# A change to a kernel

A Trainium2 kernel in Tile. Each change is traced through the code before it is run; then its result is given, and at the end why.

## The inputs

From the reference program:

~~~python
D_MODEL = 2048
BATCH = 1
SEQ = 256
DEPTH = 2
N_MIXERS = 3
ROPE_THETA = 500000.0
ROPE_FRACTION = 4
Q_BLOCK = 128
NORM_EPS = 1e-6
ADA_CHUNKS = 6
FFN_HIDDEN = -(-8 * D_MODEL // (3 * 256)) * 256
DA_HEADS = D_MODEL // 128
DA_QK_DIM = 64
DA_V_DIM = 2 * DA_QK_DIM
DA_Q_COLS = DA_HEADS * 2 * DA_QK_DIM
DA_IN = 2 * DA_Q_COLS + DA_HEADS * DA_V_DIM
SSD_INNER = 2 * D_MODEL
SSD_HEAD_DIM = 64
SSD_HEADS = SSD_INNER // SSD_HEAD_DIM
SSD_GROUPS = 8
SSD_HPG = SSD_HEADS // SSD_GROUPS
SSD_STATE = 128
SSD_CONV = 4
SSD_CHUNK = 128
SSD_CONV_DIM = SSD_INNER + 2 * SSD_GROUPS * SSD_STATE
SSD_IN = SSD_INNER + SSD_CONV_DIM + SSD_HEADS
SA_HEADS = D_MODEL // 128
SA_KV_HEADS = 4
SA_HEAD_DIM = 128
SA_REP = SA_HEADS // SA_KV_HEADS
IDX_HEADS = 16
IDX_DIM = 64
TOPK_MAX = 256
SA_IN = SA_HEADS * SA_HEAD_DIM + 2 * SA_KV_HEADS * SA_HEAD_DIM + IDX_HEADS * IDX_DIM + IDX_DIM + IDX_HEADS
kernel_name = 'hybrid_diffattn_ssd_dsa_block'
~~~

The reference program's inputs, by name, type and shape:

~~~text
x: float32 [1, 256, 2048]
c: float32 [1, 2048]
positions: int32 [1, 256]
norm1_g: float32 [2, 2048]
norm2_g: float32 [2, 2048]
ada_w: float32 [2, 2048, 12288]
ada_b: float32 [2, 12288]
ffn_w_gate_up: float32 [2, 2048, 11264]
ffn_w_down: float32 [2, 5632, 2048]
da_w_in: float32 [1, 2048, 6144]
da_w_out: float32 [1, 2048, 2048]
da_q_norm_g: float32 [1, 64]
da_k_norm_g: float32 [1, 64]
da_lambda_q1: float32 [1, 64]
da_lambda_k1: float32 [1, 64]
da_lambda_q2: float32 [1, 64]
da_lambda_k2: float32 [1, 64]
da_subln_g: float32 [1, 128]
ssd_w_in: float32 [1, 2048, 10304]
ssd_conv_w: float32 [1, 4, 6144]
ssd_conv_b: float32 [1, 6144]
ssd_dt_bias: float32 [1, 64]
ssd_a_log: float32 [1, 64]
ssd_d_skip: float32 [1, 64]
ssd_norm_g: float32 [1, 4096]
ssd_w_out: float32 [1, 4096, 2048]
sa_w_in: float32 [0, 2048, 4176]
sa_w_out: float32 [0, 2048, 2048]
sa_q_norm_g: float32 [0, 128]
sa_k_norm_g: float32 [0, 128]
sa_idx_k_norm_g: float32 [0, 64]
~~~

## The kernel

This version passes the check below. Parts that the changes do not touch are left out, as marked.

~~~python
import math
from collections import deque
from contextlib import ExitStack
import concourse.bass as bass
import concourse.tile as tile
from concourse import mybir
from concourse.bass_isa import ReduceOp
from concourse.masks import make_identity
from concourse._compat import with_exitstack
F32 = mybir.dt.float32
F32R = mybir.dt.float32r
BF16 = mybir.dt.bfloat16
I32 = mybir.dt.int32
AF = mybir.ActivationFunctionType
ALU = mybir.AluOpType
AX = mybir.AxisListType
PSUM = bass.MemoryType.PSUM
D = 2048
T = 256
F = 5632
EPS = 1e-6
NEG = -1.0e30
INV_FREQ = [1.0, 0.1939227432012558, 0.03760603070259094, 0.007292664609849453,
            0.0014142135623842478, 0.00027424818836152554, 5.3182957344688475e-05,
            1.0313385246263351e-05]
LAMBDA_INIT = 0.8 - 0.6 * math.exp(-0.3 * 0)
RAW_BUFS = 7
W_BUFS = 4
RIPE = 1
PACE = 4
EPI = 3
ADA_UNITS = 140
PIECES = {
# ... lines 34 to 40 left out
GRANULES = [(0, 256), (256, 256), (512, 512), (1024, 512), (1536, 512)]
LAG = 2
class Laid:
    def __init__(self, ap, name, rows, layer=0):
        self.ap, self.pieces = ap, PIECES[name]
        self.at, n = {}, 0
        for col, w in self.pieces:
            self.at[col] = n, w
            n += w
        self.width = n
        self.base = layer * rows * n
    def unit(self, row, col, n):
        at, w = self.at[col]
        assert w == n and row % 256 == 0
        return bass.AP(tensor=self.ap.tensor, offset=self.ap.offset + self.base + row * self.width + 256 * at,
                       ap=[[2 * n, 128], [1, 2 * n]])
def lay(w, name):
    import numpy as np
    parts = []
    for m in w:
        blocks = [m[:, c:c + n].reshape(-1, 2, 128, n).transpose(0, 2, 1, 3).reshape(m.shape[0] // 256, -1)
                  for c, n in PIECES[name]]
        parts.append(np.concatenate(blocks, axis=1).reshape(-1))
    return np.ascontiguousarray(np.concatenate(parts)[None, :])
def lay_mods(w):
    import numpy as np
    parts = []
    for v, kt, n in ((0, 4, 256), (1, 4, 256), (2, 8, 128)):
        for f in range(v * D, v * D + D, n):
            parts.append(w[:, f:f + n].reshape(16 // kt, kt, 128, n).transpose(0, 2, 1, 3).reshape(-1))
    return np.ascontiguousarray(np.concatenate(parts)[None, :])
def two_pi_parts():
    r = 2.0 * math.pi
    c1 = math.floor(r * 512.0) / 512.0
    r -= c1
    c2 = math.floor(r * 2.0 ** 21) / 2.0 ** 21
    r -= c2
    c3 = math.floor(r * 2.0 ** 33) / 2.0 ** 33
    return c1, c2, c3, r - c3
@with_exitstack
def block_kernel(ctx: ExitStack, tc: tile.TileContext, x, c, positions, norm1_g, norm2_g, ada_w, ada_b,
# ... lines 82 to 92 left out
        def __init__(self, engine, key, cost):
            self.engine, self.key, self.cost = engine, key, cost
        def __getattr__(self, name):
            fn = getattr(self.engine, name)
            def issue(dst, *a, **k):
                load[self.key] += self.cost(dst, a, k)
                return fn(dst, *a, **k)
            return issue
    def columns(ap):
        n = 1
        for d in ap.shape[1:]:
            n *= d
        return n
    pe = Metered(pe, "pe", lambda d, a, k: columns(d) * (0.42 if a and a[0].dtype == F32R else 0.84) + 3)
    dve = Metered(dve, "dve", lambda d, a, k: columns(d) * 1.04 + 65)
    const = ctx.enter_context(tc.tile_pool(name="const", bufs=1))
    rawp = ctx.enter_context(tc.tile_pool(name="rawp", bufs=RAW_BUFS))
    wp = ctx.enter_context(tc.tile_pool(name="wp", bufs=W_BUFS))
    actp = ctx.enter_context(tc.tile_pool(name="actp", bufs=4))
    rowp = ctx.enter_context(tc.tile_pool(name="rowp", bufs=1))
    t2 = ctx.enter_context(tc.tile_pool(name="t2", bufs=4))
    sm = ctx.enter_context(tc.tile_pool(name="sm", bufs=16))
    psum = ctx.enter_context(tc.tile_pool(name="psum", bufs=4, space=PSUM))
    ctx.enter_context(tc.manual_schedule())
    def bank(tag):
        return psum.tile([128, 512], F32, tag=tag, name=tag, bufs={"mm": 4, "wk": 3, "po": 1}[tag])
    def tmp(name="tmp"):
        return t2.tile([128, 512], F32, tag="t2", name=name)
    def small(n, name="sm"):
        return sm.tile([128, 8], F32, tag="sm", name=name)[:, :n]
    def small128(name):
        return t2.tile([128, 512], F32, tag="t2", name=name)[:, :128]
    def bcast(ap1, n):
        return bass.AP(tensor=ap1.tensor, offset=ap1.offset, ap=[[0, 128], [1, n]])
# ... lines 127 to 131 left out
    ripe = deque()
    ada = {"rate": 0.0, "acc": 0.0}
    free = {"wk": 3, "po": 1, "epi": EPI, "e0": 3, "e1": 1, "on": 1}
    def take(what, n=1):
        while free[what] < n:
            yield
        free[what] -= n
    def give(what, n=1):
        free[what] += n
    active = []
    pending = deque()
    def start(gen):
        if next(gen, StopIteration) is not StopIteration:
            active.append(gen)
        return gen
    gap = {"n": 0}
    hurry = []
    def step_all():
        for g in list(active):
            if next(g, StopIteration) is StopIteration:
                active.remove(g)
        gap["n"] -= 1
        if pending and gap["n"] <= 0 and pending[0][0]():
            _, g, n = pending.popleft()
            gap["n"] = n
            if next(g, StopIteration) is not StopIteration:
                active.append(g)
    def room():
        if not ada.get("metered"):
            return True
        if max(load["dve"] + 1200.0 * len(ripe), load["dma"]) > load["pe"] + ada["metered"]:
            return False
        return True
    stream = deque()
    def tick():
# ... lines 167 to 172 left out
        for r in ripe:
            r[0] -= 1
        ada["acc"] = min(ada["acc"] + ada["rate"], 4.0)
        for k in ("dve", "dma"):
            load[k] = max(load[k], load["pe"] - 4000.0)
        while ada["acc"] >= 1.0 and jobs and room():
            jobs.popleft()()
            ada["acc"] -= 1.0
        if not jobs:
            ada["acc"] = 0.0
        step_all()
    def flush_jobs(left=0):
        while len(jobs) > left:
            jobs.popleft()()
            while ripe:
                ripe.popleft()[1]()
        while ripe:
            ripe.popleft()[1]()
    def flush_steps():
        while active or pending:
            step_all()
    def step_until(gen):
        while gen in active:
            step_all()
    def pop():
        kind, fn = fifo.popleft()
        if kind == "c":
            fn()
            return
        if waiting["u"] <= 1:
            low_parts()
        done = fn()
        waiting[kind] -= 1 if done is None else done
        if kind == "u":
            tick()
    def flush():
        low_parts()
        while fifo:
            pop()
    def call(fn):
        fifo.append(("c", fn))
    def split_unit(w, row, col, n, p=wp):
        raw = rawp.tile([128, 2, 512], F32, tag="raw", name="raw")
        load["dma"] += 1270.0
        sp.dma_start(raw.rearrange("p a n -> p (a n)")[:, :2 * n], w.unit(row, col, n))
        raw = raw.rearrange("p a n -> p (a n)")[:, :2 * n].rearrange("p (a n) -> p a n", n=n)
        wh = p.tile([128, 2, 512], F32R, tag="wh", name="wh", bufs=W_BUFS)
        wl = p.tile([128, 2, 512], F32R, tag="wl", name="wl", bufs=W_BUFS)
        act.copy(wh[:, :, :n], raw)
        low_parts()
        lagging.append(lambda: dve.tensor_tensor(wl[:, :, :n], raw, wh[:, :, :n].bitcast(F32),
                                                 op=ALU.subtract))
        return wh, wl
    def low_parts():
        while lagging:
            lagging.pop(0)()
    def push_unit(w, row, col, n, mm):
        while waiting["u"] >= limit["u"]:
            pop()
        u = split_unit(w, row, col, n)
        waiting["u"] += 1
        fifo.append(("u", lambda: mm(u)))
    def load_raw(ap):
        raw = rawp.tile([128, 2, 512], F32, tag="raw", name="raw").rearrange("p a n -> p (a n)")
        sp.dma_start(raw, ap)
        return raw
    def push_raw(ap, fn):
        while len(stream) > 3:
            stream.popleft()[1]()
        raw = load_raw(ap)
        stream.append([LAG, lambda: fn(raw)])
    def products(ps, hl, half, w, n, first, last):
        h, l = hl
        wh, wl = w
        for a in range(2):
            k = 2 * half + a
            pe.matmul(ps[:, :n], h[:, k, :], wh[:, a, :n], start=first and a == 0, stop=False)
            pe.matmul(ps[:, :n], h[:, k, :], wl[:, a, :n], start=False, stop=False)
            pe.matmul(ps[:, :n], l[:, k, :], wh[:, a, :n], start=False, stop=last and a == 1)
    def feature_products(bk, hl, half, w, n, first, last):
        h, l = hl
        wh, wl = w
        for a in range(2):
            k = 2 * half + a
            for v, m in ((wh, h), (wh, l), (wl, h)):
                for f in range(n // 128):
                    o = (f % 2) * 256
                    pe.matmul(bk()[f // 2][:, o:o + 256], v[:, a, f * 128:(f + 1) * 128],
                              m[:, k, :], start=first and a == 0 and v is wh and m is h and f % 2 == 0,
                              stop=last and a == 1 and v is wl, skip_group_check=True)
    class Banks:
        def __init__(self, tags=("mm", "mm")):
            self.tags = tags
            self.b = None
        def __call__(self):
            if self.b is None:
                self.b = [bank(t) for t in self.tags]
            return self.b
    tail = []
    def push_features(bk, hq, w, row, col, n, first, last):
        def run(u, half):
            feature_products(bk, hq(), half, u, n, first and half == 0, last and half == 1)
        for half in range(2):
            push_unit(w, row + half * 256, col, n, lambda u, half=half: run(u, half))
    def push_k4(bk, hq, w, row, col, n, first, last, keep=False, between=None):
        def run(u, half):
            def block(b):
                products(bk()[b], hq()[b], half, u, n, first and half == 0, last and half == 1)
            if keep:
                tail.append(block)
                return 0
            for b in range(2):
                block(b)
                if hurry and b == 0:
                    step_all()
            return 1
# ... lines 289 to 294 left out
    def act_tiles():
        return (actp.tile([128, 4, 256], F32R, tag="ah", name="ah"),
                actp.tile([128, 4, 256], F32R, tag="al", name="al"))
    def blocks(hl):
        return [tuple(t[:, :, b * 128:(b + 1) * 128] for t in hl) for b in range(2)]
    def split_act(parts):
        h, l = act_tiles()
        for at, src in parts:
            act.copy(at(h), src)
            dve.tensor_tensor(at(l), src, at(h).bitcast(F32), op=ALU.subtract)
        return blocks((h, l))
    ident = const.tile([128, 128], F32, name="ident")
    make_identity(nc, ident)
    class Columns:
        def __init__(self, groups, st, queue):
            self.groups = groups
            self.st = st
            for i, (_, aps) in enumerate(groups):
                r = 0
                for a in aps:
                    queue.dma_start(self.st[r:r + a.shape[0], i, :], a)
                    r += a.shape[0]
        def finish(self, i):
            t = self.groups[i][0]
            n = t.shape[1]
            ps = bank("wk")
            pe.transpose(ps[:, :n], self.st[:n, i, :], ident[:n, :n])
            dve.tensor_copy(t, ps[:, :n])
    gcols = const.tile([128, 65], F32, name="gcols")
    bias_cols = [const.tile([128, 64], F32, name=f"bias{l}") for l in range(2)]
    bias_rows = ada_b.rearrange("l (v k p) -> l v k p", v=6, p=128)
    crows = rowp.tile([16, 128], F32, tag="acc", name="crows", bufs=2)
    sp.dma_start(crows, c.rearrange("o (k p) -> (o k) p", p=128))
    cols0 = Columns([
# ... lines 329 to 332 left out
                    actp.tile([128, 8, 128], F32, tag="ah", name="stage"), act)
    xt = [const.tile([128, D], F32, name=f"x_{b}") for b in range(2)]
    xq = [[xt[b][:, q * 512:(q + 1) * 512] for q in range(4)] for b in range(2)]
    ones = const.tile([128, 1], F32, name="ones")
    pool.memset(ones, 1.0)
    neghalf = const.tile([128, 16], F32, name="neghalf")
# ... lines 339 to 342 left out
    subc = const.tile([128, 1], F32, name="subc")
    def rstd_of(ss, n, count, name, out=None):
        v = small(n, name) if out is None else out
        pool.tensor_scalar(v, ss, 1.0 / count, EPS, op0=ALU.mult, op1=ALU.add)
        pool.tensor_tensor(v, v, neghalf[:, :n], op=ALU.pow)
        return v
    ssq = [[const.tile([128, 4], F32, name=f"ssq_{l}_{b}") for b in range(2)] for l in range(2)]
    def square_sum(src, dst):
        j = tmp("junk")
        act.activation(j, src, AF.Square, accum_out=dst)
    mods = {}
    def ada_job(layer, vec, finish, gate=False):
        st = {}
        last = 16 if gate else 15
        def unit(hf, k):
            def run():
                col = vec * D + hf * 1024
                raw = rawp.tile([128, 2, 512], F32, tag="raw", name="raw")
                rv = raw.rearrange("p a n -> p (a n)")
                load["dma"] += 1270.0
                if k == 16:
                    sp.dma_start(rv, bcast(ada_b[layer, col:col + 1024], 1024))
                else:
                    sp.dma_start(rv, ada_w[layer, k * 128:(k + 1) * 128, col:col + 1024])
                def use():
                    if k == 0:
                        st["acc"] = rowp.tile([128, 1024], F32, tag="acc", name="acc", bufs=2)
                        dve.tensor_scalar(st["acc"], rv, cT[:, 0:1], None, op0=ALU.mult)
                    else:
                        acc = st["acc"]
                        dve.scalar_tensor_tensor(acc, rv, 1.0 / 128.0 if k == 16 else cT[:, k:k + 1], acc,
                                                 op0=ALU.mult, op1=ALU.add)
                    if k == last:
                        acc = st["acc"]
                        ripe.append([1, lambda: finish(acc, hf)])
                ripe.append([RIPE, use])
            return run
        for hf in range(2):
            for k in range(last + 1):
                jobs.append(unit(hf, k))
    sums = tc.dram_tile([2, 8, 128], F32, name="sums")
    def to_cols(acc, finish, hf):
        def steps():
            if ada.get("by_pool"):
                row = rowp.tile([128, D], F32, tag="gate", name="row")
# ... lines 388 to 398 left out
                yield
                finish(ps[:, :8])
                give("wk")
                return
# ... lines 403 to 406 left out
            yield
            finish(ps[:, :8])
            give("wk")
        active.append(steps())
    def fin_shift(key, bias):
        t = mods["T", key] = const.tile([128, 16], F32, name=f"sh{key}")
        def f(acc, hf):
            sl = slice(8 * hf, 8 * hf + 8)
            to_cols(acc, lambda ps: dve.tensor_tensor(t[:, sl], ps, bias[:, sl], op=ALU.add), hf)
        return f
    def fin_scale(key, bias, g):
        t = mods["S", key] = const.tile([128, 16], F32, name=f"sc{key}")
        def f(acc, hf):
            sl = slice(8 * hf, 8 * hf + 8)
            def finish(ps):
                dve.tensor_tensor(t[:, sl], ps, bias[:, sl], op=ALU.add)
                dve.scalar_tensor_tensor(t[:, sl], t[:, sl], 1.0, g[:, sl], op0=ALU.add, op1=ALU.mult)
            to_cols(acc, finish, hf)
        return f
    def fin_gate(key):
        def f(acc, hf):
            if hf == 0:
                mods["G", key] = rowp.tile([128, D], F32, tag="gate", name="gate")
            for i in range(2):
                o = hf * 1024 + i * 512
                pool.partition_all_reduce(mods["G", key][:, o:o + 512], acc[:, i * 512:(i + 1) * 512], 128,
                                          ReduceOp.add)
        return f
    class Norm:
        def __init__(self, par, S, Tm):
            self.par, self.S, self.Tm = par, S, Tm
            self.ps, self.r = {}, {}
            self.h, self.whole = {}, {}
        def rstd(self, b):
            s = small(1, "ssum")
            dve.tensor_reduce(s, ssq[self.par][b], axis=AX.X, op=ALU.add)
            self.r[b] = rstd_of(s, 1, D, "rstd")
        def scaled(self, b, q, on_dve=False):
            xn = tmp("xn")
            if on_dve:
                dve.tensor_scalar(xn, xq[b][q], self.r[b], None, op0=ALU.mult)
            else:
                act.mul(xn, xq[b][q], self.r[b])
            return xn
        def transposes(self, b, q, xn, tag="wk"):
            ps = bank(tag)
            for i in range(4):
                pe.transpose(ps[:, i * 128:(i + 1) * 128], xn[:, i * 128:(i + 1) * 128], ident)
            self.ps[b, q] = ps
        def finish(self, b, q, on_act=False, later=False):
            ps = self.ps.pop((b, q))
            hm = tmp("hm")
            if q not in self.whole:
                self.whole[q] = act_tiles()
                self.h[q] = blocks(self.whole[q])
            h, l = self.h[q][b]
            hm3 = hm.rearrange("p (k t) -> p k t", k=4)
            for a in range(2):
                for i in (2 * a, 2 * a + 1):
                    k = 4 * q + i
                    o, p = hm3[:, i, :], ps[:, i * 128:(i + 1) * 128]
                    if on_act:
                        act.activation(o, p, AF.Identity, bias=self.Tm[:, k:k + 1], scale=self.S[:, k:k + 1])
                    else:
                        dve.tensor_scalar(o, p, self.S[:, k:k + 1], self.Tm[:, k:k + 1],
                                          op0=ALU.mult, op1=ALU.add)
            for a in range(2):
                k2 = slice(2 * a, 2 * a + 2)
                act.copy(h[:, k2, :], hm3[:, k2, :])
            def low():
                for a in range(2):
                    k2 = slice(2 * a, 2 * a + 2)
                    dve.tensor_tensor(l[:, k2, :], hm3[:, k2, :], h[:, k2, :].bitcast(F32), op=ALU.subtract)
            if later:
                return low
            low()
        def push_q(self, q, w, col, n, bk, features=False, between=None):
            if features:
                push_features(bk, lambda: self.whole[q], w, q * 512, col, n, q == 0, q == 3)
            else:
                push_k4(bk, lambda: self.h[q], w, q * 512, col, n, q == 0, q == 3, between=between)
        def push(self, w, col, n, bk, features=False, after=None):
            for q in range(4):
                self.push_q(q, w, col, n, bk, features)
                if after and q == 1:
                    call(after)
    def ahead_unit(end, i):
        w, col, n = end["next"]
        end.setdefault("xs", []).append(split_unit(w, i * 256, col, n, end["xp"]))
    def cross(end, norm, w, col, n, bk, leave):
        resid, xs = end["resid"], end["xs"]
        def first(b, q, halves=(0, 1)):
            for i in halves:
                products(bk()[b], norm.h[q][b], i, xs[2 * q + i], n, q == 0 and i == 0, False)
# ... lines 501 to 512 left out
        tail.clear()
        norm.finish(0, 0)
        low = norm.finish(0, 1, True, True)
        xn2 = norm.scaled(0, 2)
        resid(1)
# ... lines 518 to 520 left out
        def scale():
            xn[0] = norm.scaled(1, 0, True)
            xn[1] = norm.scaled(1, 1)
        norm.push_q(2, w, col, n, bk, between=scale)
        first(0, 0)
        first(0, 1, (0,))
        norm.transposes(0, 2, xn2)
        norm.transposes(1, 0, xn[0])
        norm.transposes(1, 1, xn[1], "po")
        first(0, 1, (1,))
        norm.finish(1, 0)
        low = norm.finish(1, 1, True, True)
        low2 = norm.finish(0, 2, False, True)
        low()
        low2()
        low_parts()
        xn2 = norm.scaled(1, 2)
        xn3 = [norm.scaled(b, 3) for b in range(2)]
        first(1, 0)
        first(1, 1, (0,))
        norm.transposes(1, 2, xn2)
        first(1, 1, (1,))
        leave()
        norm.finish(1, 2, True)
        norm.transposes(0, 3, xn3[0])
        norm.transposes(1, 3, xn3[1], "po")
        norm.push_q(3, w, col, n, bk)
        norm.finish(0, 3)
        low_parts()
        norm.finish(1, 3, True)
    def residual(ps, b, ch, gate, par, final=False):
        t = tmp("res")
        dve.tensor_tensor(t, ps, gate[:, ch * 512:(ch + 1) * 512], op=ALU.mult)
        dve.tensor_tensor(xq[b][ch], xq[b][ch], t, op=ALU.add)
        if final:
            q = sp if ch == 3 else pool
            q.dma_start(out[0, b * 128:(b + 1) * 128, ch * 512:(ch + 1) * 512], xq[b][ch])
        else:
            square_sum(xq[b][ch], ssq[par][b][:, ch:ch + 1])
    def residuals(bk, ch, key, par, final=False, blocks=(0, 1)):
        for b in blocks:
            residual(bk()[b], b, ch, mods["G", key], par, final)
    ph = ExitStack()
    dc = ph.enter_context(tc.tile_pool(name="dc", bufs=1))
    op_ = ph.enter_context(tc.tile_pool(name="op", bufs=8))
    pha = ExitStack()
    dp = pha.enter_context(tc.tile_pool(name="dp", bufs=1))
    for b in range(2):
        sp.dma_start(xt[b], x[0, b * 128:(b + 1) * 128, :])
    wide = rowp.tile([128, D], F32, tag="gate", name="junk")
    rx = []
    def row_scale(b):
        s = small(1, "ssum")
        act.activation(wide, xt[b], AF.Square, accum_out=s)
        rx.append(rstd_of(s, 1, D, "rstd"))
# ... lines 576 to 578 left out
    cT = const.tile([128, 16], F32, name="cT")
    act.activation(cT, ps[:, :16], AF.Silu)
    cT32 = dp.tile([128, 512], F32, name="cT32").rearrange("p (k m) -> p k m", m=32)
    dve.tensor_copy(cT32, cT[:, :, None].to_broadcast([128, 16, 32]))
    row_scale(1)
    c32m = dp.tile([128, 128], F32, name="c32m")
    pool.memset(c32m, 1.0 / 32.0)
    gate0 = mods["G", "m0"] = rowp.tile([128, D], F32, tag="gate", name="gate")
    posi = dc.tile([128, 2], I32, name="posi")
    pool.dma_start(posi, positions.rearrange("o (b t) -> t (o b)", t=128))
    gbs, gcol = {}, {}
    for nm, g in (("q", q_g), ("k", k_g)):
        gbs[nm] = dc.tile([128, 16], F32, name=f"gb{nm}")
        pool.dma_start(gbs[nm], bcast(g[0], 16))
        gcol[nm] = dc.tile([128, 1], F32, name=f"gc{nm}")
        for cc in range(2):
            pool.dma_start(gcol[nm][64 * cc:64 * cc + 64, :], g[0].rearrange("(d o) -> d o", o=1))
    lv = dp.tile([128, 512], F32, tag="on", name="lv", bufs=1)[:, :256].rearrange("p (i d) -> p i d", d=64)
    for i, v in enumerate((lq1, lk1, lq2, lk2)):
        pool.dma_start(lv[:, i, :], bcast(v[0], 64))
    ls = dc.tile([128, 2], F32, name="ls")
    def rotary_tables():
        posf = dc.tile([128, 2], F32, name="posf")
        dve.tensor_copy(posf, posi)
        ang = dc.tile([128, 2, 8], F32, name="ang")
        for i in range(8):
            dve.tensor_scalar(ang[:, :, i], posf, INV_FREQ[i], None, op0=ALU.mult)
        lm = tmp("lm")[:, :128].rearrange("p (i d) -> p i d", i=2)
        dve.tensor_tensor(lm, lv[:, 0:4:2, :], lv[:, 1:4:2, :], op=ALU.mult)
        dve.tensor_reduce(ls, lm, axis=AX.X, op=ALU.add)
        yield
        parts = two_pi_parts()
        trig = []
        for name, off in (("sin", 0.0), ("cos", 0.25)):
            t = dc.tile([128, 2, 8], F32, name=name)
            kk = dc.tile([128, 2, 8], F32, name=name + "k")
            kh = dc.tile([128, 2, 8], F32, name=name + "h")
            dve.tensor_scalar(kk, ang, 1.0 / (2.0 * math.pi), off, op0=ALU.mult, op1=ALU.add)
            dve.tensor_scalar(kk, kk, 1.5 * 2.0 ** 23, None, op0=ALU.add)
            dve.tensor_scalar(kk, kk, -1.5 * 2.0 ** 23, None, op0=ALU.add)
            dve.tensor_scalar(kh, kk, 1.5 * 2.0 ** 35, None, op0=ALU.add)
            dve.tensor_scalar(kh, kh, -1.5 * 2.0 ** 35, None, op0=ALU.add)
            dve.tensor_tensor(kk, kk, kh, op=ALU.subtract)
            yield
            src = ang
            for p in parts[:3]:
                dve.scalar_tensor_tensor(t, kh, -p, src, op0=ALU.mult, op1=ALU.add)
                dve.scalar_tensor_tensor(t, kk, -p, t, op0=ALU.mult, op1=ALU.add)
                src = t
            dve.tensor_tensor(kk, kk, kh, op=ALU.add)
            dve.scalar_tensor_tensor(t, kk, -parts[3], t, op0=ALU.mult, op1=ALU.add)
            if off:
                dve.tensor_scalar(t, t, math.pi / 2, None, op0=ALU.add)
            dve.tensor_scalar(t, t, 3.14159, -3.14159, op0=ALU.min, op1=ALU.max)
            trig.append(t)
            yield
        sin, cos = trig
        act.activation(sin, sin, AF.Sin)
        act.activation(cos, cos, AF.Sin)
        act.activation(ls, ls, AF.Exp)
        yield
        dve.tensor_tensor(nlam, ls[:, 1:2], ls[:, 0:1], op=ALU.subtract)
        dve.tensor_scalar(nlam, nlam, -LAMBDA_INIT, None, op0=ALU.add)
        for nm, sc in (("q", 0.125), ("k", 1.0)):
            gb, gc = gbs[nm], gcol[nm]
            A = dc.tile([128, 2, 16], F32, name=f"A{nm}")
            Bt = dc.tile([128, 2, 16], F32, name=f"B{nm}")
            g1 = gb[:, None, 0:8].to_broadcast([128, 2, 8])
            g2 = gb[:, None, 8:16].to_broadcast([128, 2, 8])
            dve.tensor_tensor(A[:, :, 0:8], cos, g1, op=ALU.mult)
            dve.tensor_tensor(A[:, :, 8:16], cos, g2, op=ALU.mult)
            dve.tensor_tensor(Bt[:, :, 0:8], sin, g2, op=ALU.mult)
            dve.tensor_scalar(Bt[:, :, 0:8], Bt[:, :, 0:8], -1.0, None, op0=ALU.mult)
            dve.tensor_tensor(Bt[:, :, 8:16], sin, g1, op=ALU.mult)
            tabs[nm] = (A, Bt)
            for cc in range(2):
                dve.memset(gc[64 * cc:64 * cc + 16, :], 1.0)
            if sc != 1.0:
                dve.tensor_scalar(gc, gc, sc, None, op0=ALU.mult)
            yield
    tabs = {}
    nlam = dc.tile([128, 1], F32, name="nlam")
    negm = []
    for qb in range(2):
        m = dc.tile([128, 512], BF16, name=f"negm{qb}")
        pool.memset(m, 0.0)
        for k0 in range(128 * qb, 512, 128 * (qb + 1)):
            mk = m[:, k0:k0 + 128]
            pool.affine_select(out=mk, in_=mk, pattern=[[-1, 128]], compare_op=ALU.is_ge, fill=NEG,
                               base=0, channel_multiplier=1)
        negm.append(m)
    identb = dc.tile([128, 128], BF16, name="identb")
    dve.tensor_copy(identb, ident)
    S0 = const.tile([128, 16], F32, name="S0")
    T0 = const.tile([128, 16], F32, name="T0")
    xT = [dp.tile([128, 4, 256], F32, tag=t, name=f"x{t}", bufs=2) for t in ("qT", "qT", "kT", "kT")]
    whole, hq = {}, {}
    def turn_x(q, b):
        xn = tmp("xn")
        dve.tensor_scalar(xn, xq[b][q], rx[b], None, op0=ALU.mult)
        ps = bank("wk")
        for i in range(4):
            pe.transpose(ps[:, i * 128:(i + 1) * 128], xn[:, i * 128:(i + 1) * 128], ident)
        act.copy(xT[q][:, :, b * 128:(b + 1) * 128], ps.rearrange("p (k t) -> p k t", k=4))
    def modulate(gi):
        f, n = GRANULES[gi]
        hms = []
        for k in range(f // 128, (f + n) // 128, 2):
            q, half = k // 4, k % 4 // 2
            if q not in whole:
                whole[q] = act_tiles()
                hq[q] = blocks(whole[q])
            hm = tmp("hm").rearrange("p (k t) -> p k t", k=2)
            hms.append((k // 2, whole[q], slice(2 * half, 2 * half + 2), hm))
            for i in range(2):
                dve.tensor_scalar(hm[:, i, :], xT[q][:, 2 * half + i, :], S0[:, k + i:k + i + 1],
                                  T0[:, k + i:k + i + 1], op0=ALU.mult, op1=ALU.add)
        yield
        for _, (h, l), k2, hm in hms:
            act.copy(h[:, k2, :], hm)
        yield
        for at, (h, l), k2, hm in hms:
            dve.tensor_tensor(l[:, k2, :], hm, h[:, k2, :].bitcast(F32), op=ALU.subtract)
            made_halves.add(at)
    made_halves = set()
    def item(vec, f, u):
        at = ((vec * 8 + f // 256) * 4 + u) * 131072
        return bass.AP(tensor=ada_m.tensor, offset=ada_m.offset + at, ap=[[1024, 128], [1, 1024]])
    def sums_of(vec, f, n, tag):
        st, items = {}, []
        def use(raw, sub, u):
            if sub == 0 and u == 0:
                st["ps"] = bank(tag)
            o = sub * 256
            for a in range(4):
                k = 4 * u + a
                pe.matmul(st["ps"][32 * a:32 * a + 32, o:o + 256], cT32[:, k, :], raw[:, a * 256:(a + 1) * 256],
                          start=(u == 0), stop=(u == 3), tile_position=(0, 32 * a), skip_group_check=True)
            if u == 3 and o + 256 == n:
                st["sb"] = tmp("adasb")
                act.copy(st["sb"][:, :n], st["ps"][:, :n])
        for sub in range(n // 256):
            for u in range(4):
                items.append((item(vec, f + 256 * sub, u), lambda raw, sub=sub, u=u: use(raw, sub, u)))
        return st, items
    def granule(gi):
        f, n = GRANULES[gi]
        sl = slice(f // 128, (f + n) // 128)
        nk = n // 128
        out_ = []
        for vec in range(2):
            st, items = sums_of(vec, f, n, ("po", "wk")[vec])
            def finish(vec=vec, st=st):
                ps2 = bank("wk")
                for i in range(nk):
                    pe.matmul(ps2[:, i:i + 1], st["sb"][:, i * 128:(i + 1) * 128], c32m[:, 0:1], start=True, stop=True)
                t = S0 if vec else T0
                dve.tensor_tensor(t[:, sl], ps2[:, :nk], b_cols[0, vec][:, sl], op=ALU.add)
                if vec:
                    dve.scalar_tensor_tensor(t[:, sl], t[:, sl], 1.0, n1c[0][:, sl], op0=ALU.add, op1=ALU.mult)
                    active.append(modulate(gi))
            out_ += [(it, None) for it in items[:-1]] + [(items[-1], finish)]
        return out_
    gate = {"next": 0, "raws": []}
    def gate_load():
        c = gate["next"]
        if c < 16 and not gate["raws"]:
            gate["next"] += 1
            for u in range(2):
                at = (64 + 2 * c + u) * 131072
                gate["raws"].append(load_raw(bass.AP(tensor=ada_m.tensor, offset=ada_m.offset + at,
                                                     ap=[[1024, 128], [1, 1024]])))
    def gate_sum():
# ... lines 752 to 763 left out
        def steps():
            yield
            pe.matmul(ps[:, 128:256], c32m, sb, start=True, stop=True, skip_group_check=True)
            yield
            o = slice(c * 128, c * 128 + 128)
            dve.tensor_tensor(gate0[:, o], gate0[:, o], ps[:, 128:256], op=ALU.add)
        active.append(steps())
    oT = [[] for _ in range(4)]
    wi = da_in[0]
# ... lines 773 to 775 left out
    def epilogue(nm, dst, n, src):
# ... lines 777 to 798 left out
        for b in range(2):
            rt = dp.tile([128, 8, 16], F32, tag="rt", name="rt", bufs=2)
# ... lines 801 to 822 left out
    def complete(n):
        hg, i = keys[n]
        if i == 2:
            ready[n] = part[n]
            return
        def steps():
            while hg >= 2 and begun[hg - 2] < 3:
                yield
            nm = "qk"[i]
            dst = dp.tile([128, 4, 256], F32, tag=f"{nm}T", name=f"{nm}T", bufs=2)
            yield from epilogue(nm, dst, n, part[n])
        start(steps())
# ... lines 835 to 838 left out
    def attend(hg, qb, heads):
# ... lines 840 to 927 left out
        on = dp.tile([128, 512], F32, tag="on", name="on", bufs=1)
# ... lines 929 to 940 left out
        oh = op_.tile([128, 4, 128], F32R, tag="oh", name="oh")
        ol = op_.tile([128, 4, 128], F32R, tag="ol", name="ol")
        act.activation(oh, ps3, AF.Copy, scale=subc)
        dve.scalar_tensor_tensor(ol, ps3, subc, oh.bitcast(F32), op0=ALU.mult, op1=ALU.subtract)
        give("wk")
        oT[hg].append((oh, ol))
    for hg in range(4):
        for qb, heads in ((0, (0, 1, 2, 3)), (1, (0, 1)), (1, (2, 3))):
            pending.append((lambda hg=hg: index[hg, 0] in ready and index[hg, 1] in ready,
                            attend(hg, qb, heads), PACE))
    rq = [[dc.tile([128, 8], F32, name=f"rq{hg}_{b}") for b in range(2)] for hg in range(4)]
    hold = {}
    def put_aside(n, bk):
        hg, i = keys[n]
        fresh = n not in part
        if fresh:
            tag = ("oh", "ol", "v")[i]
            part[n] = [(dp if i == 2 else op_).tile([128, 4, 128], F32, tag=tag, name=f"part{tag}",
                                                    bufs=8).rearrange("p a n -> p (a n)") for b in range(2)]
        for b in range(2):
            if fresh:
                act.copy(part[n][b], bk[b])
            else:
                dve.tensor_tensor(part[n][b], part[n][b], bk[b], op=ALU.add)
    def push_step(n, half, first, last):
        hg, i = keys[n]
        if first:
            hold[n] = Banks()
        bk, q = hold[n], half // 2
        def run(u):
            assert half in made_halves
            for b in range(2):
                products(bk()[b], hq[q][b], half % 2, u, 512, first, last)
                if hurry and b == 0:
                    step_all()
        push_unit(wi, half * 256, i * D + hg * 512, 512, run)
        if last:
            call(lambda: put_aside(n, bk()))
    A, B = 6, 12
    order = [(n, 0) for n in range(A)] + [(n, 0) for n in range(A, B)]
    order += [(n, 1) for n in range(B - 1, A - 1, -1)]
    order += [(0, 1), (1, 1), (0, 2), (0, 3), (1, 2), (1, 3)]
    order += [(n, h) for n in range(2, A) for h in (1, 2, 3)]
    order += [(n, h) for n in range(A - 1, -1, -1) for h in (4, 5)]
    order += [(n, h) for n in range(A) for h in (6, 7)]
    order += [(n, h) for n in range(A, B) for h in (2, 3, 4, 5, 6, 7)]
    def stays(at):
        n, others = order[at][0], set()
        for m, _ in order[at + 1:]:
            if m == n:
                return len(others) < 2
            others.add(m)
        return False
    first = granule(0)
    raws = [load_raw(it[0]) for it, _ in first[:6]]
    turn_x(0, 0)
    for i in range(8):
        if i == 2:
            turn_x(0, 1)
        if i == 6:
            for k in range(3):
                cols0.finish(k)
            dve.tensor_scalar(subc, gcols[:, 64:65], 1.0 - LAMBDA_INIT, None, op0=ALU.mult)
        first[i][0][1](raws[i])
        if i < 2:
            raws.append(load_raw(first[6 + i][0][0]))
    for _, finish in first:
        if finish:
            finish()
    while active:
        step_all()
    ada_job(0, 3, fin_shift("f0", b_cols[0, 3]))
    ada_job(0, 4, fin_scale("f0", b_cols[0, 4], n2c[0]))
    todo = deque()
    for gi in range(1, 5):
        todo.extend(granule(gi))
    def ada_items(n):
        for _ in range(n):
            if todo:
                (ap, use), finish = todo.popleft()
                push_raw(ap, use)
                if finish:
                    stream.append([LAG + 1, finish])
    open_ = set()
    pace = 0.0
    for at, (n, half) in enumerate(order):
        pace += 4 / 3
        if at > 1 and pace >= 2:
            ada_items(2)
            pace -= 2
        if at == 2:
            call(lambda: active.append(rotary_tables()))
        if at in (3, 4, 6, 7, 9, 10):
            call(lambda i=2 + (at - 3) // 3 * 2 + at % 3: turn_x(i // 2, i % 2))
        if at == 40:
            sp.dma_start(gate0, bcast(ada_b[0, 2 * D:3 * D], D))
        if at == 12:
            call(lambda: ada.update(rate=0.25))
        if at == 36:
            call(lambda: ada.update(rate=0.75))
        last = not stays(at)
        push_step(n, half, n not in open_, last)
        open_.add(n)
        if last:
            open_.discard(n)
            if not any(m == n for m, _ in order[at + 1:]):
                call(lambda n=n: complete(n))
        if at >= 60 and half in (2, 5):
            call(gate_load)
        if at >= 60 and half in (4, 7):
            call(gate_sum)
    wo = da_out[0]
    call(lambda: hurry.append(1))
    bks = {ch: Banks() for ch in range(4)}
    rest = Banks(("wk", "wk"))
    end = {"next": (ffn_gu[0], 0, 512)}
    aside = [xq[0][2], xq[0][3]]
    def until_output(g):
        while len(oT[g]) < 2:
            step_all()
    def keep_sum():
        for b in range(2):
            act.copy(aside[b], bks[0]()[b])
    def read_x(b, qs):
        for q in qs:
            pool.dma_start(xq[b][q], x[0, b * 128:(b + 1) * 128, q * 512:(q + 1) * 512])
    def add_sums(ch):
        assert gate["next"] == 16 and not gate["raws"], gate["next"]
        if ch == 2:
            flush_jobs()
        for b in range(2):
            ps = (bks[ch] if ch else rest)()[b]
            if ch == 0:
                dve.tensor_tensor(aside[b], aside[b], ps, op=ALU.add)
                ps = aside[b]
            residual(ps, b, ch, mods["G", "m0"], 1)
        if ch == 0:
            read_x(0, (2, 3))
    def attention_over():
        flush_steps()
        hurry.clear()
        read_x(1, range(4))
        pha.close()
        phx = end["phx"] = ExitStack()
        end["xp"] = phx.enter_context(tc.tile_pool(name="xp0", bufs=1))
    for ch, g in [(ch, g) for ch in range(3) for g in range(3)]:
        if ch == 0:
            call(lambda g=g: until_output(g))
        push_k4(bks[ch], lambda g=g: oT[g], wo, g * 512, ch * 512, 512, g == 0, g == 2 and ch == 0,
                between=(lambda: call(gate_sum)) if ch < 2 else None)
        if ch < 2:
            call(gate_load)
        if (ch, g) == (0, 2):
            call(keep_sum)
# ... lines 1095 to 1101 left out
    def leave_da():
        end["phx"].close()
        ph.close()
    def dump(end):
        flush()
        for b in range(2):
            for t in tail:
                t(b)
            end["resid"](b)
        end["leave"]()
        for b in range(2):
            sp.dma_start(out[0, b * 128:(b + 1) * 128, :], xt[b])
    end.update(resid=lambda b: residuals(bks[3], 3, "m0", 1, blocks=(b,)), leave=leave_da)
    if upto == "da":
        dump(end)
        return
    def ffn(layer, end, first_jobs, final):
# ... lines 1119 to 1123 left out
        def enter():
            end["leave"]()
            if layer == 0:
                ssd_consts()
            st["low"] = low.enter_context(tc.tile_pool(name=f"low{layer}", bufs=1))
            st["top"] = top.enter_context(tc.tile_pool(name=f"top{layer}", bufs=1))
            first_jobs()
            ada.update(rate=len(jobs) / 164, metered=0, by_pool=True)
        aT = []
        def gate_done(bk, sg):
            for b in range(2):
                t = tmp("sg")
                act.activation(t, bk()[b], AF.Silu)
                sg.append(t)
        def up_done(j, bk, sg):
            for b in range(2):
                dve.tensor_tensor(sg[b], sg[b], bk()[b], op=ALU.mult)
            def rest():
                yield
                t = st["top" if j < 6 else "low"].tile([128, 4, 256], F32, name=f"aT_{j}")
                for b in range(2):
                    ps = bank("wk")
                    for i in range(4):
                        pe.transpose(ps[:, i * 128:(i + 1) * 128], sg[b][:, i * 128:(i + 1) * 128], ident)
                    act.copy(t[:, :, b * 128:(b + 1) * 128], ps.rearrange("p (k t) -> p k t", k=4))
                aT.append(t)
            active.append(rest())
        hl = {}
        def split(j):
            hl[j] = split_act([(lambda t, a=a: t[:, 2 * a:2 * a + 2, :], aT[j][:, 2 * a:2 * a + 2, :])
                               for a in range(2)])
# ... lines 1155 to 1168 left out
        def down():
            flush_jobs()
            ada_job(layer, 5, fin_gate(key), gate=True)
            ada["rate"] = 34 / 72
        def free_top():
            top.close()
            if not final:
                phx = ExitStack()
                nxt["xp"] = phx.enter_context(tc.tile_pool(name=f"xp{layer + 1}", bufs=1))
                nxt["leave"] = lambda: (phx.close(), low.close())
# ... lines 1179 to 1205 left out
    H = {}
    def ssd_consts():
        const2 = ctx.enter_context(tc.tile_pool(name="const2", bufs=1))
        for nm, n in (("cw0", 96), ("cw1", 96), ("cb", 80), ("dsk", 64), ("aneg", 64), ("dtb", 64)):
            H[nm] = const2.tile([128, n], F32, name=nm)
    def ssd_load():
        cwv = conv_w[0].rearrange("w (k p) -> (w k) p", p=128)
        H["cols"] = Columns([(H["cw0"], [cwv[0:96]]), (H["cw1"], [cwv[96:192]]),
                             (H["cb"], [conv_b[0].rearrange("(k p) -> k p", p=128),
                                        ssd_ng[0].rearrange("(k p) -> k p", p=128)])],
                            rawp.tile([128, 8, 128], F32, tag="raw", name="stage"), pool)
        for nm, v in (("dsk", d_skip), ("aneg", a_log), ("dtb", dt_bias)):
            act.dma_start(H[nm], bcast(v[0], 64))
    def ssd_finish():
        for i in range(3):
            H["cols"].finish(i)
        act.activation(H["aneg"], H["aneg"], AF.Exp)
        dve.tensor_scalar(H["aneg"], H["aneg"], -1.0, None, op0=ALU.mult)
    def jobs0():
        ada_job(1, 0, fin_shift("m1", b_cols[1, 0]))
        ada_job(1, 1, fin_scale("m1", b_cols[1, 1], n1c[1]))
        ada_job(1, 3, fin_shift("f1", b_cols[1, 3]))
        ada_job(1, 4, fin_scale("f1", b_cols[1, 4], n2c[1]))
# ... lines 1229 to 1233 left out
    S = {}
    norm = Norm(0, mods["S", "m1"], mods["T", "m1"])
    acd = tc.dram_tile([64, 256], F32, name="acd")
    def enter():
        end["leave"]()
        S["y0"] = ph.enter_context(tc.tile_pool(name="y0", bufs=1))
        sd = phd.enter_context(tc.tile_pool(name="sd", bufs=1, side="right"))
        S["cb"] = sd.tile([128, 8, 384], F32, name="cb")
        for nm in ("dt", "acum"):
            S[nm] = sd.tile([128, 2, 64], F32, name=nm)
        for nm in ("toend", "eac1"):
            S[nm] = sd.tile([128, 64], F32, name=nm)
        S["gp"] = phd.enter_context(tc.tile_pool(name="gp", bufs=1, side="right"))
        bp = S["bp"] = phb.enter_context(tc.tile_pool(name="bp", bufs=1, side="right"))
        S["all1"] = bp.tile([128, 128], F32, name="all1")
        pool.memset(S["all1"], 1.0)
        tri = S["tri"] = bp.tile([128, 128], F32, name="tri")
# ... lines 1251 to 1253 left out
        S["bc"] = bp.tile([128, 16, 256], F32, name="bc")
        ada_job(1, 2, fin_gate("m1"), gate=True)
        ada.update(rate=0.0)
    def tap(j, ct):
        t = H[f"cw{j // 2}"]
        i = (j % 2) * 48 + ct
        return t[:, i:i + 1]
    def conv_tile(src, d, ct):
        act.activation(d, src, AF.Identity, bias=H["cb"][:, ct:ct + 1], scale=tap(3, ct))
        for j in range(3):
            m = 3 - j
            dve.scalar_tensor_tensor(d[:, m:], src[:, :256 - m], tap(j, ct), d[:, m:], op0=ALU.mult, op1=ALU.add)
    def conv_features(banks, n, dst, cts):
        for k in range(n):
            conv_tile(banks[k // 2][:, (k % 2) * 256:(k % 2) * 256 + 256], dst[:, k, :], cts + k)
            yield
        act.activation(dst, dst, AF.Silu)
        yield
# ... lines 1272 to 1275 left out
        def transposes(p):
            ps = bank("wk")
            for i in range(min(2, n - p)):
                for b in range(2):
                    pe.transpose(ps[:, i * 256 + b * 128:i * 256 + (b + 1) * 128],
                                 dst[:, p + i, b * 128:(b + 1) * 128], ident)
            return ps
# ... lines 1283 to 1295 left out
    def step_sizes(ps):
        bp, dt, acum = S["bp"], S["dt"], S["acum"]
        xr, e, z, z2, s = [bp.tile([128, 2, 64], F32, name=f"dt_{i}") for i in range(5)]
# ... lines 1299 to 1338 left out
        at = bp.tile([64, 256], F32, name="at")
# ... lines 1340 to 1343 left out
    def state_products():
# ... lines 1345 to 1358 left out
        S["y1"] = ph.enter_context(tc.tile_pool(name="y1", bufs=1))
        S["gq"] = phq.enter_context(tc.tile_pool(name="gq", bufs=1, side="right"))
        load_decay(0)
        yield
    def hb(ap):
        return ap[:, :, None].to_broadcast([128, 8, 64])
    def h3(ap):
        return ap.rearrange("p (h d) -> p h d", d=64)
    def x_steps(g, banks):
        gp, h0 = S["gp"], 8 * g
        xc = gp.tile([128, 4, 256], F32, tag="xc", name="xc")
        yield from conv_features(banks, 4, xc, 4 * g)
        for b in range(2):
# ... lines 1372 to 1376 left out
            if b == 0:
                while g and ("done", g - 1) not in S:
                    yield
                xdt = S["xdt", g] = gp.tile([128, 2, 512], F32, tag="xdt", name="xdt")
                xsd = S["xsd", g] = gp.tile([128, 2, 512], F32, tag="xsd", name="xsd")
# ... lines 1382 to 1384 left out
    def load_decay(g):
        abc = S["abc", g] = S["gq"].tile([128, 8, 256], F32, tag="abc", name="abc")
        sp.dma_start(abc, bass.AP(tensor=acd.tensor, offset=acd.offset + 8 * g * 256,
                                  ap=[[0, 128], [256, 8], [1, 256]]))
    def y_steps(g, banks):
# ... lines 1390 to 1392 left out
        sz = S["gq"].tile([128, 2, 512], F32, tag="sz", name="sz")
# ... lines 1394 to 1404 left out
        def masked(b):
            cbd = cb[:, g, 0:128] if b == 0 else cb[:, g, 256:384]
            dve.tensor_tensor(dec[b], dec[b], cbd[:, None, :].to_broadcast([128, 8, 128]), op=ALU.mult)
        def intra(b):
            py = bank("wk")
            for h in range(8):
                pe.matmul(py[:, h * 64:(h + 1) * 64], dec[b][:, h, :], xdt[:, b, h * 64:(h + 1) * 64],
                          start=True, stop=True)
            return py
# ... lines 1414 to 1419 left out
        yield
        while xg[g] in active:
            yield
        xdt, xsd = S["xdt", g], S["xsd", g]
# ... lines 1424 to 1457 left out
        yT = S["yT", g] = S["y0" if g < 4 else "y1"].tile([128, 2, 4, 128], F32, name=f"yT{g}")
# ... lines 1459 to 1488 left out
                def then():
                    yield from last
                    yield from state_products()
# ... lines 1492 to 1496 left out
    def split(cp, g):
        if g == 7 and cp == 0:
            flush_steps()
        hl[cp, g] = split_act([(lambda t, b=b: t[:, :, b * 128:(b + 1) * 128], S["yT", g][:, b]) for b in range(2)])
    call(lambda: ada.update(rate=len(jobs) / ADA_UNITS))
    for g in range(8):
        bk = Banks()
        norm.push(wi, 4096 + g * 512, 512, bk, True)
        def take_x(g=g, bk=bk):
            if g:
                step_until(xg[g - 1])
            xg[g] = start(x_steps(g, bk()))
# ... lines 1509 to 1511 left out
        def take_z(g=g, bk=bk):
            yg[g] = start(y_steps(g, bk()))
# ... lines 1514 to 1516 left out
    def free_work():
        phq.close()
        phd.close()
        phx = ExitStack()
        nxt["xp"] = phx.enter_context(tc.tile_pool(name="xp_s", bufs=1))
        nxt["leave"] = lambda: (phx.close(), ph.close())
# ... lines 1523 to 1553 left out
_INS = ['x', 'c', 'positions', 'norm1_g', 'norm2_g', 'ada_w', 'ada_b', 'ada_m', 'ffn_w_gate_up', 'ffn_w_down',
# ... lines 1555 to 1557 left out
def kernel(**inputs):
# ... lines 1559 to 1563 left out
    for name in _INS:
# ... lines 1565 to 1571 left out
        args.append(nc.dram_tensor(f"in_{name}", a.shape, mybir.dt.from_np(a.dtype), kind="ExternalInput").ap())
    o = nc.dram_tensor("out_0", (1, T, D), F32, kind="ExternalOutput").ap()
# ... lines 1574 to 1578 left out
~~~

## The check

Each version is built for the chip and then run in the instruction-level simulator with its race detector on. The run must end, and the outputs must be finite and agree with the reference within bounds. A version can fail by a data race, a semaphore race, a deadlock, NaN or inf, wrong values, a read of memory that it has not written, or a refusal by the build. The simulator fills memory that was never written with NaN and refuses most reads of bytes that still belong to an earlier tile. Tile gives a tile its slot at its first write; tiles of one tag take their slots in the order in which the code first writes them, while other ready work may be reordered; a deadlock over slots is found when the kernel is built. The race detector takes semaphore waits and drains, with what follows from them, as order. Queue order serves between TensorE's matmuls and transposes, except in the row-tile case below; on another engine it does not order a compute instruction's write after an earlier compute instruction's read, whatever the distance. It also counts as data races, when nothing orders them, two engines on one PSUM bank and 32-partition quadrant, reads included; two matmuls from different row tiles of one tiling mode into one bank and quadrant; and two Pool instructions in which different Q7 cores both read or both write the same 16 partitions, the cores being counted from each operand's start partition. A wait on an engine's compute instruction covers its earlier compute instructions. Most reads of SBUF or PSUM bytes last written under another tensor's name are refused, padding included.

## Change 1, to the kernel above

~~~diff
--- before.py
+++ after.py
@@ -676,6 +676,7 @@
     def turn_x(q, b):
         xn = tmp("xn")
         dve.tensor_scalar(xn, xq[b][q], rx[b], None, op0=ALU.mult)
+        yield
         ps = bank("wk")
         for i in range(4):
             pe.transpose(ps[:, i * 128:(i + 1) * 128], xn[:, i * 128:(i + 1) * 128], ident)
@@ -993,20 +994,22 @@
         return False
     first = granule(0)
     raws = [load_raw(it[0]) for it, _ in first[:6]]
-    turn_x(0, 0)
+    for _ in turn_x(0, 0):
+        pass
     for i in range(8):
         if i == 2:
-            turn_x(0, 1)
-        if i == 6:
+            for _ in turn_x(0, 1):
+                pass
+        if i == 4:
             for k in range(3):
                 cols0.finish(k)
             dve.tensor_scalar(subc, gcols[:, 64:65], 1.0 - LAMBDA_INIT, None, op0=ALU.mult)
         first[i][0][1](raws[i])
         if i < 2:
             raws.append(load_raw(first[6 + i][0][0]))
-    for _, finish in first:
-        if finish:
-            finish()
+        if i == 5:
+            first[3][1]()
+    first[7][1]()
     while active:
         step_all()
     ada_job(0, 3, fin_shift("f0", b_cols[0, 3]))
@@ -1025,19 +1028,19 @@
     pace = 0.0
     for at, (n, half) in enumerate(order):
         pace += 4 / 3
-        if at > 1 and pace >= 2:
+        if at > 3 and pace >= 2:
             ada_items(2)
             pace -= 2
-        if at == 2:
+        if at == 14:
             call(lambda: active.append(rotary_tables()))
         if at in (3, 4, 6, 7, 9, 10):
-            call(lambda i=2 + (at - 3) // 3 * 2 + at % 3: turn_x(i // 2, i % 2))
+            call(lambda i=2 + (at - 3) // 3 * 2 + at % 3: active.append(turn_x(i // 2, i % 2)))
         if at == 40:
             sp.dma_start(gate0, bcast(ada_b[0, 2 * D:3 * D], D))
         if at == 12:
             call(lambda: ada.update(rate=0.25))
-        if at == 36:
-            call(lambda: ada.update(rate=0.75))
+        if at in (36, 48, 72):
+            call(lambda r={36: 0.7, 48: 0.4, 72: 0.9}[at]: ada.update(rate=r))
         last = not stays(at)
         push_step(n, half, n not in open_, last)
         open_.add(n)
~~~

### Trace

**Step 1. The hunks.**
- Hunk 1: `turn_x` gains a `yield` between the DVE write of `xn` (tag `t2`, 4 bufs) and `bank("wk")`, the transposes and the copy into `xT[q]`. It becomes a generator.
- Hunk 2: the two direct calls are drained with `for _ in turn_x(...)`. The `cols0.finish` calls and `subc` move from i = 6 to i = 4. `first[3][1]()` runs after item 5 and `first[7][1]()` after the loop.
- Hunk 3: `ada_items` starts at `at > 3` instead of `at > 1`; `rotary_tables` moves from at = 2 to at = 14; the six queued `turn_x` are appended to `active`; the job rate changes at 36, 48 and 72.

**Step 2. Does every caller of `turn_x` drive the generator?** Direct calls: (0,0) and (0,1), both drained by a `for`. Queued calls: at = 3, 4, 6, 7, 9, 10 give i = 2..7, so (1,0) to (3,1), each put on `active`. `step_all` advances `active` with `next` and removes what ends. All eight bodies run to the end. `rx[b]` was filled by both `row_scale` calls earlier. None is left unstarted.

**Step 3. Are `b_cols`, `n1c` and `subc` written before the earlier reads?** `granule(0)` has n = 256, so four items per vec: index 3 carries the vec 0 finish and index 7 the vec 1 finish. At i = 4, `cols0.finish(0..2)` runs before item 4. At i = 5, `first[3][1]()` reads `b_cols[0, 0]`, and `st["sb"]` was written at i = 3 under u == 3. `subc` reads `gcols`, written just above. T0 is written at i = 5. S0 is written after the loop, and only that finish appends `modulate(0)`. The old code ran the same two finishes from the same list; indices 3 and 7 are its only non-None entries. This closes.

**Step 4. PSUM in the opening loop.** Vec 0 uses `po`, copied out at i = 3. The three `cols0.finish` banks at i = 4 are transient and come before vec 1's `wk` tile at item 4. At i = 5, `ps2` is a second live `wk` beside vec 1's open sum: 2 of 3. They are different banks, so the `start=True` of `ps2` cannot clear vec 1's written-bits; the Trainium skill's PSUM page limits that clearing to the one 2 KiB bank and the quadrants written. Vec 1's four column tiles share row tile 0, as before.

**Step 5. Can `xT` be read before `turn_x` finishes?** `modulate(1)` covers k = 2, 3, so q = 0, which is already complete. `modulate(2)` is the first reader of q = 1 and follows 24 items. A queued turn needs two `step_all` calls. The q = 1 turns are pushed at 3 and 4, while the 24th item comes near at = 18. For q = 2 the turns are pushed at 6 and 7 with the reader near 30, and for q = 3 at 9 and 10 with the reader near 43. The write precedes the read in code order, so Tile tracks it.

**Step 6. Does the later start of `ada_items` break `assert half in made_halves`?** Pace, in binary floating point where 4/3 is rounded down:
- Old: pairs at 2, 3, 4; at 5 the value lands just under 2, so there is none; then 6, 7, 9, 10, 12, 13, 15, 16, 18. Cumulative items at 10: 14.
- New: pace is 6.67 at 4, so pairs at 4, 5, 6, 7, 8, 9, 10 leave 0.67; at 11 it is just under 2, so none; then 12, 13, 15, 16, 18. Cumulative items at 10: 14.

From at = 10 on the two agree, so halves 2..7 keep their old margin. Granule 1 moves: its eighth item goes from 6 to 7. Half 1 is first needed by unit 12. `push_raw` keeps at most three older entries, so the finish has run by the pushes of at = 9 even without the countdown. `modulate(1)` then needs three ticks, which the pushes 9, 10 and 11 give. Unit 12 is popped at push 12 plus the limit. The `tick` lines for the stream are left out, but the forced drain alone suffices. Closed.

**Step 7. Can `t2` run out now that `xn` lives across a tick?** Each turn has a unit behind it in the fifo: tick A runs g1 part 1; tick B runs g1 part 2, then g2 part 1, because g1 is earlier in `active`. So one `xn` is live at a time. Beside it may be an `adasb` (about one tick until its finish) and one `hm` of `modulate(1)`: three of four. `modulate(2)`, with two `hm` tiles, comes near push 20, after the last turn (push 10 plus the lag). `lm` in `rotary_tables` is made and read inside one step, beside at most two `hm` and one `adasb`, which is four. No slot cycle arises.

**Step 8. `wk` with queued turns.** The bank of `turn_x` is allocated, written and copied within one step. Beside it lives the vec 1 sum; `ps2` of a finish is also confined to its call. At most two are live. The counted users in the epilogue and attention (`take("wk")`) start only after `complete`, at 49 or later.

**Step 9. Is rotary at 14 too late?** The users of `tabs`, `gcol` and `nlam` are the epilogue and attention. Order lengths are 12 + 6 + 6 + 12 + 12, so (0, 7) is index 49, the first completion. Rotary needs about eight steps, counting its yields: after step 1, two per trig, one after the activations, two tables. It is done near push 26. `lv` (tag `on`, one buf) is read in its first step, well before the `on` of `attend`. `sin`, `cos` and the `dc` tiles have the same writers as before.

**Step 10. Job rates.** 64 jobs come from the two `ada_job` calls. New sum: 24·0.25 = 6; 12·0.7 = 8.4; 24·0.4 = 9.6; 24·0.9 = 21.6; 45.6 at index 96, against 51 before. `room()` returns True without `metered`, so at most one job runs per tick and the raw peak matches that at 0.75, which already issues on consecutive ticks. Including the finish entries the ripe load is 0.9·17/16 = 0.96 per tick, under one, should the omitted tick lines serve only one per tick.
`acc` has two bufs: the fourth accumulator starts near 99, after the second finish near 81. The gap is 18 ticks against 21. A `wk` wait inside `to_cols` that long would be needed to cycle; its steps are partly left out, so this is the thinnest margin. Any leftover jobs would be forced by `flush_jobs()` in `add_sums(2)`.

**Step 11. Weighing.** No arithmetic changes. The riskiest new access is the later copy into `xT[q]`, closed by the 24 items before `modulate(2)`; next comes the `t2` hold, closed by the order in `list(active)`. The remaining doubt is slot timing around `acc` and attention at the new rates. The forecast is a pass.

Verdict before the run: it passes the check (chance of passing: 87 in 100).

### Result

The version passed the check. It also gave the right result on a Trainium2 chip.

## Why change 1 passed

A near version read memory that it had not written, or went out of bounds:

~~~text
RuntimeError: Attempt to read data for sbuf tensor bias0_87 (id: 8) accessed memory that's uninitialized
~~~

From that version to this one:

~~~diff
--- before.py
+++ after.py
@@ -1001,5 +1001,5 @@
             for _ in turn_x(0, 1):
                 pass
-        if i == 6:
+        if i == 4:
             for k in range(3):
                 cols0.finish(k)
~~~

The change moves the first shift finish into the opening loop. After item 5, `first[3][1]()` adds `b_cols[0, vec][:, sl]` with vec 0 into `T0`. Those columns are filled only by `cols0.finish(k)`, whose last line is `dve.tensor_copy(t, ps[:, :n])`. The changed kernel runs the three calls under `if i == 4:`, so the writes are traced before the read and Tile orders the pair.

The near version differs in that one condition. With `if i == 6:`, the finish at i = 5 reads the bias tile before any write of it has been traced, and Tile by itself gives a read no dependency on a write that comes later in the code. The message names `bias0_87` as uninitialized. The tile is allocated as `name=f"bias{l}"`. The definition of `b_cols` is left out and the message names no instruction, so the reader is likely the `dve.tensor_tensor` in the vec 0 `finish`.

The deciding rule comes from the check and the message: memory never written may not be read by a `dve.tensor_tensor`, the likely reader here. In the kernel before the change `if i == 6:` was safe, because `for _, finish in first:` ran both finishes after the loop. The near version on a chip: not run.

The trace in hindsight. The forecast was right. Step 3 decided it: it placed `cols0.finish(0..2)` at i = 4, ahead of the read of `b_cols[0, 0]` by `first[3][1]()` at i = 5. The last step named the `xT[q]` copy as the riskiest access, while the near version shows that the bias read depends on a single condition.

The recounts hold: 14 items by at = 10 in both versions, index 49 for the first completion, and 45.6 against 51 for the job sum.

Steps 6 and 10 leaned on left-out lines of `tick` and `to_cols`. The pass settles step 10's doubt that the two `acc` slots might cycle, and step 7's `t2` slots, as far as the build goes. The right result on the chip is reported too.

To carry over. When a deferred finish is moved earlier into a setup loop, list every tile it reads and check that the call filling each one, here `cols0.finish` for the bias columns, is traced at an earlier trip or earlier in the same trip.
